# A change to a kernel

A Trainium2 kernel in raw Bass. Each change is traced through the code before it is run; then its result is given, and at the end why.

## The inputs

From the reference program:

~~~python
D_MODEL = 1024
BATCH = 1
SEQ = 512
DEPTH = 1
CHUNK = 64
Q_BLOCK = 128
EPS = 1e-6
NEG_INF = -1e30
N_ATTN_HEADS = 8
HEAD_DIM = D_MODEL // (2 * N_ATTN_HEADS)
V_HEAD_DIM = 2 * HEAD_DIM
QK_WIDTH = N_ATTN_HEADS * 2 * HEAD_DIM
ATTN_WIDTH = N_ATTN_HEADS * V_HEAD_DIM
D_RNN = (5 * D_MODEL) // 4
RNN_BLOCK = 64
N_RNN_BLOCKS = D_RNN // RNN_BLOCK
CONV_WIDTH = 4
RG_C = 8.0
N_BRANCH = 2
IN_SPLITS = (QK_WIDTH, 2 * QK_WIDTH, 2 * QK_WIDTH + ATTN_WIDTH,
             2 * QK_WIDTH + ATTN_WIDTH + D_RNN, 2 * QK_WIDTH + ATTN_WIDTH + 2 * D_RNN)
IN_COLS = 2 * QK_WIDTH + ATTN_WIDTH + 2 * D_RNN + N_BRANCH * D_MODEL
PEER_HEADS = 8
PEER_N_KEYS = 128
PEER_N_EXPERTS = PEER_N_KEYS ** 2
PEER_QDIM = 256
PEER_HALF = PEER_QDIM // 2
PEER_TOPK = 16
PEER_BLOCK = 128
MEM_LEN = 256
HEAD_DIM_2 = 64
ATTN_WIDTH_2 = D_MODEL // 2
N_Q_HEADS = ATTN_WIDTH_2 // HEAD_DIM_2
N_KV_HEADS = N_Q_HEADS // 4
Q_PER_KV = N_Q_HEADS // N_KV_HEADS
WINDOW = 128
BLOCK = 128
def setup_inputs(seed=0):
    out = dict(first_inputs(seed))
    for name, value in second_inputs(seed + 1).items():
        if name != "x":
            out[name + "_2"] = value
    return out
def setup_inputs(seed=0):
    import zlib
    import numpy as np
    out = dict(_drawn_inputs(seed))
    spreads = {}
    factors = {'b_gate': 4.836,
     'q_norm_g': 3.118,
     'k_norm_g': 2.879,
     'lambda_k2': 5.692,
     'subln_g': 2.781,
     'b_rg_a': 8.0,
     'b_rg_x': 8.0,
     'g_ffn1_2': 2.948,
     'g_mix_2': 3.229,
     'g_q_2': 8.0,
     'g_k_2': 8.0,
     'sinks_2': 200.0,
     'b_dw_2': 17.972,
     'g_conv_ln_2': 17.658,
     'b_conv_ln_2': 44.163,
     'g_mem_2': 8.0,
     'g_mq_2': 8.0,
     'g_mk_2': 8.0,
     'g_ffn2_2': 3.291}
    for name, (base, spread) in spreads.items():
        noise = np.random.default_rng([zlib.crc32(name.encode()), seed]).standard_normal(out[name].shape)
        drawn = base * np.exp(spread * noise) if base else spread * noise
        out[name] = jnp.asarray(drawn.astype(out[name].dtype))
    for name, factor in factors.items():
        out[name] = (out[name] * factor).astype(out[name].dtype)
    return out
~~~

## The kernel

This version passes the check below. Parts that the changes do not touch are left out, as marked.

~~~python
from contextlib import ExitStack
import concourse.bass as bass
from concourse import mybir
F32 = mybir.dt.float32
F32R = mybir.dt.float32r
BF16 = mybir.dt.bfloat16
U32 = mybir.dt.uint32
I32 = mybir.dt.int32
ALU = mybir.AluOpType
ACT = mybir.ActivationFunctionType
AX_X = mybir.AxisListType.X
T = 512
# ... lines 13 to 19 left out
def _cols():
    at = 0
    for name, n in (("norm1_g", 8), ("b_gate", 16), ("q_norm_g", 1), ("k_norm_g", 1), ("subln_g", 1),
# ... lines 23 to 26 left out
        PCOLS[name] = at
        at += n
    return at
NP = _cols()
C_ID, C_ONE, C_BLK, C_IOTA, C_PERM, C_MASK2, C_MASK1, C_INVF, C_EPS, C_EPS2, C_HPI, NC_ = (
# ... lines 32 to 37 stand in the diff
        if c < 10:
            u += [("w_in", x + c + i, 1024) for i in range(2) for x in (24, 34)]
        if 0 < c < 8:
# ... lines 41 to 49 left out
        u += [("w_in", h, 1024), ("w_in", 8 + h, 1024), ("w_in", 16 + h, 1024)]
        u += [("w_in", 44 + h, 1024)] * (h >= EARLY)
# ... lines 52 to 63 stand in the diff
    for f in ("1", "2"):
        if f == "2":
# ... lines 66 to 75 left out
class Signal:
    def __init__(self, sem, step=1):
        self.sem, self.step, self.n, self.at = sem, step, 0, {}
    def up(self, *names):
        self.n += self.step
        for name in names:
            self.at[name] = self.n
        return self.sem
class Blank:
    def then_inc(self, sem, n):
        return self
# ... lines 87 to 92 left out
class Waits:
    def __init__(self, eng, units):
        self.eng, self.seen, self.units, self.j = eng, {}, units, 0
    def wait_ge(self, signal, name):
        counting = not self.eng
        v = name if isinstance(name, int) else signal.at.get(name, 0) if counting else signal.at[name]
        if v > self.seen.get(id(signal), 0) and not counting:
            self.seen[id(signal)] = v
            self.eng.wait_ge(signal.sem, v)
    def unit(self, name, i):
        j = self.j
        assert self.units[j][:2] == (name, i), (self.units[j], name, i)
        self.j += 1
        return j
def f(ap):
    return ap.bitcast(F32)
# ... lines 109 to 161 left out
    for _ in side:
# ... lines 163 to 165 left out
def peer_order():
    out, s = [], 0
    def u(n):
        nonlocal s
        for _ in range(min(n, 1024 - s)):
            out.append(("u", s))
            s += 1
# ... lines 173 to 200 stand in the diff
    u(1024)
    return out
def mixer_order():
    out, queries, mem, held, bank, before, at = [], set(), set(), set(), {}, {0: "ug", 1: "u"}, 0
    state = {"scores": -1}
    def take(x):
        nonlocal at
# ... lines 208 to 212 left out
        bank[x] = (b, before[b])
        before[b] = x
# ... lines 215 to 217 left out
        for part in "abc":
# ... lines 219 to 275 left out
    for _ in q_proj(0):
# ... lines 277 to 296 left out
        for _ in g:
            pass
    return out, bank
def build(nc, a, out):
    with ExitStack() as ctx:
        signals = []
        def signal(name, step=1):
            signals.append(Signal(ctx.enter_context(nc.semaphore(name)), step))
            return signals[-1]
        base = 16512
        pos = [base]
        def at(name, cols, dt, offset=None, size=4):
            off = pos[0] if offset is None else offset
            t = nc.alloc_sbuf_tensor_at(name, [128, cols], dt, offset=off)
            if offset is None:
                pos[0] += (cols * size + 31) // 32 * 32
            return t, off
        NRAW, NW = 5, 5
        raw_t, _ = at("raw", NRAW * 1024, F32)
        whl_t, _ = at("whl", NW * 2048, F32R)
        X_t, _ = at("X", 4096, F32)
        H_t, h_off = at("H", 8192, F32R)
# ... lines 319 to 326 stand in the diff
        idb_t, _ = at("idb", 128, BF16, size=2)
        m2b_t, _ = at("m2b", 256, BF16, size=2)
        m1b_t, _ = at("m1b", 64, BF16, size=2)
# ... lines 330 to 337 stand in the diff
        def cst(c, n):
            return cst_t[:, c:c + n]
        def prm(name, i=0, n=1):
            return prm_t[:, PCOLS[name] + i:PCOLS[name] + i + n]
        ident, ones, blk, iota = cst(C_ID, 128), cst(C_ONE, 128), cst(C_BLK, 128), cst(C_IOTA, 128)
        perm, invf, eps, eps2, hpi = cst(C_PERM, 128), cst(C_INVF, 1), cst(C_EPS, 1), cst(C_EPS2, 1), cst(C_HPI, 1)
        def cut(ap, n, w=512):
            return [ap[:, w * k:w * k + w] for k in range(n)]
        X = cut(X_t, 8)
        Hh, Hl = cut(H_t, 8), cut(H_t[:, 4096:8192], 8)
        scr = cut(scr_t, 10)
# ... lines 349 to 354 stand in the diff
            return ST_t[:, o:o + n]
        def raw(j):
            return raw_t[:, j % NRAW * 1024:j % NRAW * 1024 + units[j][2]]
        def whi(j, o=0, n=None):
# ... lines 359 to 366 stand in the diff
        pos_in, mem_in = signal("positions_landed", 16), [signal(f"memory_landed{i}", 16) for i in range(4)]
        gate_out = [signal(f"gate_stored{i}", 16) for i in range(3)]
        gate_in = [signal(f"gate_landed{i}", 16) for i in range(4)]
        spilled = [signal(f"acts_stored{i}", 16) for i in range(3)]
        g_out = [signal(f"weights_of_experts_stored{i}", 16) for i in range(2)]
        ga_in = [signal(f"acts_and_weights_landed{i}", 16) for i in range(4)]
        x_out = signal("result_stored", 16)
# ... lines 374 to 386 left out
        small = [sm_t[:, 128 + 32 * i:160 + 32 * i] for i in range(4)]
        o_root = [scr[8]] * 7 + [scr[7]]
        mh, ml = cut(S_t[:, 8192:12288], 8), cut(S_t[:, 12288:16384], 8)
        qh, ql = [region(15360, 512), region(14336, 512)], [region(15872, 512), region(14848, 512)]
        vals = sm_t[:, 0:128].rearrange("p (c b k) -> p c b k", c=2, b=4)
        idxf = sm_t[:, 128:256].rearrange("p (c b k) -> p c b k", c=2, b=4)
        idxu = su_t[:, 0:128].rearrange("p (c b k) -> p c b k", c=2, b=4)
# ... lines 394 to 403 stand in the diff
            p %= 4
            return GA_t[:, 2048 * p:2048 * p + 1024], GA_t[:, 2048 * p + 1024:2048 * p + 2048]
# ... lines 406 to 424 left out
        choice = peer_order()
# ... lines 426 to 444 left out
        def tensor(eng, e):
            q = Waits(eng, units)
            def triple(o, lh, ll, h, l, start, stop):
                e.matmul(o, lh, h, start=start, stop=False, skip_group_check=True)
# ... lines 449 to 455 stand in the diff
                    last = triple(o[:, 0:n], whi(j)[:, c], wlo(j)[:, c], hh[k], hl[k],
                                  start and k == 0, stop and k == kk - 1)
                if k == kk - 1:
                    last.then_inc(prod.up(("w", j), done), 1)
            def two(j, outs, hh, hl, ready, done):
                for k in range(8):
# ... lines 462 to 468 stand in the diff
            def sums(tag, sq, b, lhs=ones):
                for k, s in enumerate(sq):
                    q.wait_ge(act, ("sq", tag, k))
                    last = e.matmul(b, lhs, s, start=k == 0, stop=k == len(sq) - 1, skip_group_check=True)
# ... lines 473 to 478 left out
            def first_half(m):
                j = q.unit("w_brr", 2 * m)
                q.wait_ge(act if m < 4 else dve, [("xr_raw", 8), ("xr_raw", 9), ("gelu", 8), ("gelu", 9)][m] if m < 4 else ("m", m - 4))
                linear(j, bank[m % 4], rh[0:5], rl[0:5], [("rnn", c) for c in range(5)], ("brr1", m), range(5), 5, stop=False)
            def rnn_products(pair):
# ... lines 484 to 490 stand in the diff
                    elif c > 7:
                        q.wait_ge(act, ("r_sig", c - 2))
                    triple(bank[b], whi(j, 0, 128), wlo(j, 0, 128), cvh[c % 4], cvl[c % 4], True, True).then_inc(
# ... lines 494 to 496 left out
                    triple(bank[b + 1], whi(j, 128, 128), wlo(j, 128, 128), cvh[c % 4], cvl[c % 4], True, True).then_inc(
# ... lines 498 to 532 left out
            def first_attention():
                for step in attention:
# ... lines 535 to 550 left out
                    elif what == "v0":
# ... lines 552 to 556 left out
                        e.matmul(bank[1], blk, qkf[i][0], start=True, stop=True, skip_group_check=True).then_inc(
# ... lines 558 to 584 left out
                    elif what == "scores":
# ... lines 586 to 595 left out
                        for c in range(2):
                            b, r, t = bank[2 + 2 * (n % 2) + c], slice(64 * c, 64 * c + 64), slice(128 * qb, 128 * qb + 128)
                            triple(b[:, 0:keys], q_h[r, t], q_l[r, t], k_h[r, 0:keys], k_l[r, 0:keys], True, False)
                            last = e.matmul(b[:, keys - 64:keys], idb_t[:, :], m1b_t[:, :], start=False, stop=True,
                                            skip_group_check=True)
# ... lines 601 to 623 left out
                    elif what == "last":
                        before = ("gate_raw", 7)
                        for o in step[1]:
                            q.wait_ge(act, before)
                            q.wait_ge(act, ("o_sq", o))
                            e.matmul(bank[1], ones, ohf[o], start=True, stop=True, skip_group_check=True).then_inc(
# ... lines 630 to 647 left out
            def experts():
# ... lines 649 to 652 left out
                for step in choice:
# ... lines 654 to 665 left out
                    elif what == "pq":
# ... lines 667 to 669 left out
                        if n == 0:
# ... lines 671 to 673 left out
                            two(j, (bank[2], bank[0]), Hh, Hl, h2, (("pq", 0), ("u", 0)))
                        else:
                            q.wait_ge(dve, ("pq", n - 1))
                            linear(j, bank[2], Hh, Hl, h2, ("pq", n))
                    elif what == "sk":
# ... lines 679 to 685 stand in the diff
                            t = slice(128 * b, 128 * b + 128)
                            last = triple(bank[3][:, t], qh[c][:, t], ql[c][:, t], whi(j), wlo(j), True, True)
                        last.then_inc(prod.up(("w", j), ("sk", n)), 1)
                    elif what == "over":
# ... lines 690 to 693 left out
                        if z:
                            q.wait_ge(dve, ("over", z - 1))
                        for b in range(4):
                            c = slice(128 * b, 128 * b + 128)
# ... lines 698 to 722 stand in the diff
                                    m = 4 * half + d
                                    if p == 0 and i == 0:
                                        if g:
# ... lines 726 to 733 stand in the diff
                                    if p == 3 and i == 1:
                                        last.then_inc(prod.up(("pv", g, m), *([("w", j)] if d == 3 else [])), 1)
# ... lines 736 to 767 left out
            def mixer():
# ... lines 769 to 780 left out
                e.matmul(bank[0], blk, khf, start=True, stop=True, skip_group_check=True).then_inc(prod.up("ks2"), 1)
                for c in range(2):
# ... lines 783 to 791 left out
                    if c == 0:
                        q.wait_ge(dve, ("glu", 0))
                        q.wait_ge(dve, "k2_scaled")
                        e.matmul(bank[1], perm, klf, start=True, stop=True, skip_group_check=True).then_inc(
# ... lines 796 to 806 left out
                for step in mixing:
# ... lines 808 to 854 left out
                    elif what == "scores":
# ... lines 856 to 865 left out
                        for c in range(2):
# ... lines 867 to 869 left out
                            if i < 4:
                                last = e.matmul(b[:, 0:keys], idb_t[:, :], m2b_t[:, 256 - keys:256], start=False, stop=True,
                                                skip_group_check=True)
# ... lines 873 to 916 left out
        def scalar(eng, e):
# ... lines 918 to 928 left out
            def copy(o, x):
                return e.activation(o, x, ACT.Copy)
            def split(upto):
                while hi_done[0] < min(upto, len(units)):
                    j = hi_done[0]
                    q.wait_ge(w_in[j % NRAW], 16 * (j // NRAW + 1))
                    q.wait_ge(prod, ("w", j - NW) if j >= NW else 0)
                    copy(whi(j), raw(j)).then_inc(w_hi.up(), 1)
                    hi_done[0] += 1
# ... lines 938 to 1027 left out
            def first_attention():
                for step in attention:
# ... lines 1030 to 1066 left out
                    elif what == "g1":
# ... lines 1068 to 1070 left out
                        copy(scr[9], bank[1]).then_inc(act.up(("gate_raw", h)), 1)
# ... lines 1072 to 1084 left out
                    elif what == "turn":
# ... lines 1086 to 1090 left out
                        copy(dts[n % 2][0][:, 0:keys], tbank[:, 0:keys]).then_inc(act.up(("turn_hi", n)), 1)
# ... lines 1092 to 1096 left out
                    elif what == "last":
# ... lines 1098 to 1100 left out
                        for o in step[1]:
                            q.wait_ge(dve, ("o_scaled", o))
                            copy(oh[o], olf[o]).then_inc(act.up(("o_hi", o)), 1)
            def merge():
                for m in range(8):
# ... lines 1106 to 1111 left out
                    copy(mh[m], s).then_inc(act.up(("merged_hi", m)), 1)
                for m in range(8):
                    weights("w_out", m)
            def experts():
                norm("2", X, lambda k: (dve, ("x", "1", k)), scr, scr[8], bank[7], Hh)
                for step in choice:
                    what = step[0]
                    if what == "u":
                        i, k = step[1] // 8, step[1] % 8
                        if k == 0 and i:
                            weights("pu", i)
                        if k == 7:
                            q.wait_ge(prod, ("u", i))
                            if i > 2:
                                q.wait_ge(spilled[i % 3], ("act", i - 3))
                            run(ACT.Gelu_apprx_tanh, scr[7 + i % 3], bank[i % 2]).then_inc(act.up(("acts", i)), 1)
                    elif what == "pq":
                        h, c = step[1:]
                        n = 2 * h + c
                        weights("w_pq", n)
                        if n == 0:
                            weights("pu", 0)
                        q.wait_ge(prod, ("pq", n))
                        q.wait_ge(prod, ("sk", n - 2) if n > 1 else ("out", 7))
                        copy(qh[c], bank[2]).then_inc(act.up(("pq_hi", n)), 1)
                    elif what == "sk":
                        weights("sk", 2 * step[1] + step[2])
# ... lines 1139 to 1152 stand in the diff
                        for p in range(4):
                            weights("pv", (2 * g + half) * 4 + p)
                            if half == 0 and g < 15:
                                acts(g + 1, (p,))
            def acts(g, ps=range(4)):
                for p in ps:
# ... lines 1159 to 1164 left out
                    copy(wac[g % 2][0][:, 1024 * p:1024 * p + 1024], ga(n)[1]).then_inc(act.up(("wact_hi", n)), 1)
            def ffn(tag):
# ... lines 1167 to 1170 left out
                for gi in range(4):
                    for i in range(FG[gi][0], sum(FG[gi])) if gi < 3 else ():
# ... lines 1173 to 1184 left out
                        copy(hid(i)[0], s).then_inc(act.up(("hid_hi", tag, i)), 1)
# ... lines 1186 to 1192 left out
            def before_mixer():
# ... lines 1194 to 1197 left out
                run(ACT.Sin, cs, scr[3], scale=-1.0, bias=hpi).then_inc(act.up("cos"), 1)
# ... lines 1199 to 1202 left out
            def mixer():
# ... lines 1204 to 1212 left out
                for c in range(2):
                    q.wait_ge(prod, ("mem", 2 + c))
                    copy(mvlf[c], bank[4 + c][:, 0:256]).then_inc(act.up(("mv_raw", c)), 1)
# ... lines 1216 to 1234 left out
                for step in mixing:
# ... lines 1236 to 1260 left out
                    elif what == "mparts":
# ... lines 1262 to 1265 left out
                        copy(mvh[c], bank[mixbank["mr", c][0]][:, 0:256]).then_inc(act.up(("mv_hi", c)), 1)
# ... lines 1267 to 1272 left out
                    elif what == "cend":
                        for c in range(2):
# ... lines 1275 to 1277 left out
                            copy(yh[4 + c], ylf[4 + c]).then_inc(act.up(("y_hi", 4 + c)), 1)
# ... lines 1279 to 1300 left out
                    elif what == "values":
# ... lines 1302 to 1305 left out
                        copy(ylf[row][64:128, t], obank[64:128, o + 128:o + 256]).then_inc(act.up(("mixed", n)), 1)
                        if n % 4 == 3:
                            q.wait_ge(act, ("mixed", n))
                            copy(yh[row], ylf[row]).then_inc(act.up(("y_hi", row)), 1)
# ... lines 1310 to 1318 left out
        def vector(eng, e):
            q, lo_done = Waits(eng, units), [0]
            def then(inst, *names):
                inst.then_inc(dve.up(*names), 1)
                q.wait_ge(dve, dve.n)
            def tt(o, x, y, op):
                return e.tensor_tensor(o, x, y, op)
            def ts(o, x, s1, op0, s2=None, op1=None):
                if op1 is None:
                    return e.tensor_scalar(o, x, s1, None, op0)
                return e.tensor_scalar(o, x, s1, s2, op0, op1)
            def stt(o, x, s, y, op0, op1):
                return e.scalar_tensor_tensor(out=o, in0=x, scalar=s, in1=y, op0=op0, op1=op1)
# ... lines 1332 to 1340 stand in the diff
                mid()
                for k in range(9):
# ... lines 1343 to 1345 left out
                    if k:
                        q.wait_ge(act, ("hhi", tag, k - 1))
                        tt(lo[k - 1], sq[k - 1], f(hi[k - 1]), ALU.subtract).then_inc(dve.up(("h", tag, k - 1)), 1)
            def gains(name):
                return [prm(name, k) for k in range(8)]
            def scalars():
# ... lines 1352 to 1356 left out
                e.tensor_reduce(sm_t[:, 1:2], sm_t[:, 192:256], AX_X, ALU.add).then_inc(dve.up("lambda_sums"), 1)
# ... lines 1358 to 1374 left out
                ts(nsp, sq[3], -8.0, ALU.mult).then_inc(dve.up("softplus"), 1)
            def conv4(c):
# ... lines 1377 to 1381 left out
                stt(cv, pad[i][:, 29:541], w[0], cv, ALU.mult, ALU.add).then_inc(dve.up(("conv", c)), 1)
                q.wait_ge(act, ("conv_hi", c))
                tt(cvl[c % 4], cv, f(cvh[c % 4]), ALU.subtract).then_inc(dve.up(("conv_parts", c)), 1)
            def rnn_gates(pair):
# ... lines 1386 to 1390 left out
                for c in pair:
                    m = scr[3 * (c % 2) + 2]
                    q.wait_ge(act, ("decay2", c))
                    stt(m, rhf[c], 1.0, m, ALU.add, ALU.mult).then_inc(dve.up(("mult2", c)), 1)
# ... lines 1395 to 1401 left out
                for c in pair:
                    q.wait_ge(act, ("rnn_hi", c))
                    tt(rl[c], rlf[c], f(rh[c]), ALU.subtract).then_inc(dve.up(("rnn", c)), 1)
# ... lines 1405 to 1526 left out
            def experts():
                norm("2", X, gains("norm2_g"), scr, scr[8], Hh, Hl)
                q.wait_ge(prod, ("out", 7))
                for step in choice:
# ... lines 1531 to 1534 left out
                    elif what == "pq":
# ... lines 1536 to 1541 left out
                        tt(ql[c], bank[2], f(qh[c]), ALU.subtract).then_inc(dve.up(("pq", n)), 1)
                    elif what == "sk":
# ... lines 1544 to 1546 left out
                        q.wait_ge(prod, ("sk", n))
# ... lines 1548 to 1576 left out
                    elif what == "soft":
                        t3, mxs = TS.rearrange("p (g k) -> p g k", k=16), sm_t[:, 0:32]
                        wide = mxs.unsqueeze(2).to_broadcast([128, 32, 16])
                        then(e.tensor_reduce(mxs, t3, AX_X, ALU.max))
                        tt(t3, t3, wide, ALU.subtract).then_inc(dve.up("shifted"), 1)
                        q.wait_ge(act, "shares")
                        then(e.tensor_reduce(mxs, t3, AX_X, ALU.add))
                        then(e.reciprocal(mxs, mxs))
                        then(tt(t3, t3, wide, ALU.mult), "soft")
# ... lines 1586 to 1604 stand in the diff
                        for p in range(4):
                            weights("pv", (2 * g + half) * 4 + p)
                            if half == 0 and g < 15:
                                acts(g + 1, (p,))
                        for d in range(4):
                            m = 4 * half + d
                            q.wait_ge(prod, ("pv", g, m))
                            tt(X[m], X[m], bank[m], ALU.add).then_inc(dve.up(("pv", g, m)), 1)
            def acts(g, ps=range(4)):
                for p in ps:
# ... lines 1615 to 1620 left out
                    tt(wac[g % 2][1][:, c], y, f(wac[g % 2][0][:, c]), ALU.subtract).then_inc(dve.up(("wact", g, p)), 1)
            def ffn(tag):
# ... lines 1623 to 1625 left out
                for gi in range(4):
                    for i in range(FG[gi][0], sum(FG[gi])) if gi < 3 else ():
# ... lines 1628 to 1634 left out
                        tt(hid(i)[1], s, f(hid(i)[0]), ALU.subtract).then_inc(dve.up(("hid", tag, i)), 1)
                    if gi:
                        for m in range(8):
                            weights("wd" + f_, (gi - 1) * 8 + m)
                            q.wait_ge(prod, ("down", tag, gi, m))
                            stt(X[m], bank[down_bank(gi, m)], 0.5, X[m], ALU.mult, ALU.add).then_inc(
# ... lines 1641 to 1662 left out
            def mixer():
# ... lines 1664 to 1686 left out
                for step in mixing:
# ... lines 1688 to 1720 left out
                    elif what == "ccentre":
                        q.wait_ge(prod, "csum1")
                        for c in range(2):
                            stt(ylf[4 + c], bank[mixbank["cs1"][0]], -1.0 / 256, ylf[4 + c], ALU.mult, ALU.add).then_inc(
                                dve.up(("c_centre", c)), 1)
                    elif what == "cend":
                        for c in range(2):
# ... lines 1728 to 1731 left out
                            tt(yl[4 + c], ylf[4 + c], f(yh[4 + c]), ALU.subtract).then_inc(dve.up(("y", 4 + c)), 1)
                    elif what == "scores":
# ... lines 1734 to 1741 left out
                        if largest_ is None:
                            ts(nm, mx, -0.125, ALU.mult).then_inc(dve.up(("mmax", n)), 1)
                        else:
                            then(stt(mx, mx, 0.125, largest_, ALU.mult, ALU.max))
                            then(ts(nm, mx, -1.0, ALU.mult), ("mmax", n))
                            tt(sink, largest_, nm, ALU.add).then_inc(dve.up(("sinks", n)), 1)
# ... lines 1748 to 1761 left out
                    elif what == "turn":
# ... lines 1763 to 1767 left out
                        tt(d[1], t[0], f(d[0]), ALU.subtract).then_inc(dve.up(("mturned", n)), 1)
                    elif what == "values" and step[1] % 4 == 3:
                        row = mix_row(step[1])
                        q.wait_ge(act, ("y_hi", row))
                        tt(yl[row], ylf[row], f(yh[row]), ALU.subtract).then_inc(dve.up(("y", row)), 1)
                for m in range(8):
                    weights("w_out2", m)
                    q.wait_ge(prod, ("out2", m))
                    tt(X[m], X[m], bank[m % 2], ALU.add).then_inc(dve.up(("x", "4", m)), 1)
            def by_position(x, b, turned, sin_done, done):
                s = scr[9]
                q.wait_ge(prod, turned)
                tt(s, b, cos_t[:, 512:1024], ALU.mult).then_inc(dve.up(sin_done), 1)
                tt(x, x, cos_t[:, 0:512], ALU.mult).then_inc(dve.up(), 1)
                q.wait_ge(dve, dve.n)
                tt(x, x, s, ALU.add).then_inc(dve.up(done), 1)
# ... lines 1784 to 1786 left out
            experts()
            ffn("3")
# ... lines 1789 to 1805 stand in the diff
            e.tensor_scalar(y, pad[1][:, 32:544], wd2[1][30], prm("b_dw_2", 1), ALU.mult, ALU.add).then_inc(pool.up(), 1)
            for j in range(30):
                z = scr[6 + j % 2]
                e.tensor_scalar(z, pad[1][:, 2 + j:514 + j], wd2[1][j], 0.0, ALU.mult, ALU.add).then_inc(pool.up(), 1)
                q.wait_ge(pool, pool.n)
                e.tensor_tensor(y, y, z, ALU.add).then_inc(pool.up(("cv", j)), 1)
        def sync(eng, e):
            q, loaded = Waits(eng, units), [0]
            def load(upto):
                while loaded[0] < min(upto, len(units)):
# ... lines 1816 to 1822 stand in the diff
                load(q.unit(name, i) + NW - 1 + NRAW)
            def load_x(name):
# ... lines 1825 to 1891 left out
            def load_ga(p):
                x, y = ga(p)
                if p < 4:
                    for i in range(2):
                        q.wait_ge(g_out[i], ("g", 6 + i))
# ... lines 1897 to 1904 left out
            def experts():
                for step in choice:
                    what = step[0]
                    if what == "u":
                        i, k = step[1] // 8, step[1] % 8
                        if k == 0 and i:
                            weights("pu", i)
                        if k == 7:
                            q.wait_ge(act, ("acts", i))
                            e.dma_start(ad[i, :, :], scr[7 + i % 3]).then_inc(spilled[i % 3].up(("act", i)), 16)
                    elif what == "pq":
                        weights("w_pq", 2 * step[1] + step[2])
                        if step[1:] == (0, 0):
                            weights("pu", 0)
                    elif what == "sk":
# ... lines 1920 to 1926 stand in the diff
                        for p in range(4):
                            load_ga(p)
                for p in range(4):
                    load_ga(4 + p)
                for g in range(16):
                    for half in range(2):
                        for p in range(4):
                            weights("pv", (2 * g + half) * 4 + p)
                            if half == 0 and g < 14:
                                load_ga(4 * (g + 2) + p)
# ... lines 1937 to 1982 left out
        def _(eng):
            sync(eng, eng)
        @block.scalar
        def _(eng):
            scalar(eng, eng)
        @block.vector
        def _(eng):
            vector(eng, eng)
        @block.gpsimd
        def _(eng):
            gpsimd(eng, eng)
        @block.tensor
        def _(eng):
# ... lines 1996 to 2027 left out
    d["w_pq"] = tiles(z["w_peer_q"][0])
# ... lines 2029 to 2093 left out
~~~

## The check

Each version is built for the chip and then run in the instruction-level simulator with its race detector on. The run must end, and the outputs must be finite and agree with the reference within bounds. A version can fail by a data race, a semaphore race, a deadlock, NaN or inf, wrong values, a read of memory that it has not written, or a refusal by the build. The simulator fills memory that was never written with NaN and refuses most reads of bytes that still belong to an earlier tile. The race detector takes semaphore waits and drains, with what follows from them, as order. Queue order serves between TensorE's matmuls and transposes, except in the row-tile case below; on another engine it does not order a compute instruction's write after an earlier compute instruction's read, whatever the distance. It also counts as data races, when nothing orders them, two engines on one PSUM bank and 32-partition quadrant, reads included; two matmuls from different row tiles of one tiling mode into one bank and quadrant; and two Pool instructions in which different Q7 cores both read or both write the same 16 partitions, the cores being counted from each operand's start partition. A wait on an engine's compute instruction covers its earlier compute instructions. Most reads of SBUF or PSUM bytes last written under another tensor's name are refused, padding included.

## Change 1, to the kernel above

~~~diff
--- before.py
+++ after.py
@@ -32,6 +32,9 @@
     0, 128, 256, 384, 512, 640, 896, 960, 961, 962, 963, 964)
 FG = [(0, 8), (8, 8), (16, 6)]
 EARLY = 0
+def pool_makes_low(unit):
+    name, i, _ = unit
+    return name == "w_pq" or name == "pu" and (i < 48 or i < 120 and i % 4 == 0)
 def unit_order():
     u = []
     for c in range(0, 12, 2):
@@ -52,12 +55,13 @@
     for m in range(8):
         u += [("w_bra", m, 1024)]
     u += [("w_out", m, 1024) for m in range(8)]
-    U = [("pu", i, 1024) for i in range(128)]
-    for j in range(16):
-        u += [("w_pq", j, 1024), U.pop(0), U.pop(0), ("sk", j, 128), U.pop(0)]
-        if j % 2:
-            u += [U.pop(0) for _ in range(4)]
-    u += U
+    for step in peer_order():
+        if step[0] == "pq":
+            u += [("w_pq", 2 * step[1] + step[2], 1024)] + [("pu", 0, 1024)] * (step[1:] == (0, 0))
+        elif step[0] == "sk":
+            u += [("sk", 2 * step[1] + step[2], 128)]
+        elif step[0] == "u" and step[1] % 8 == 0 and step[1]:
+            u += [("pu", step[1] // 8, 1024)]
     for g in range(16):
         for half in range(2):
             u += [("pv", (g * 2 + half) * 4 + p, 1024) for p in range(4)]
@@ -173,28 +177,27 @@
     for h in range(8):
         for c in range(2):
             out.append(("pq", h, c))
-            u(16)
+            u(7 if c else 9)
             out.append(("sk", h, c))
-            u(8)
+            u(5 if c else 3)
         for step in (("cand", h), ("best", h), ("pick", h, 0), ("pick", h, 1)):
             out.append(step)
-            u(8)
+            u(6)
     out.append(("soft",))
     u(20)
     for z in range(3):
         out.append(("over", z))
         u(6)
     left = 8 * (128 - s // 8 - 9)
-    for q in range(3):
+    for q in range(2):
         out.append(("rows", q))
     for q in range(128):
-        if q + 3 < 128:
-            out.append(("rows", q + 3))
-        for k in range(4 * q, 4 * q + 4):
-            out.append(("g", k))
-            if k % 4 == 3 and q:
-                out.append(("put", q - 1))
-            u((k + 1) * left // 512 - k * left // 512)
+        if 0 < q < 127:
+            out.append(("rows", q + 1))
+        out.append(("g", q))
+        if q:
+            out.append(("put", q - 1))
+        u((q + 1) * left // 128 - q * left // 128)
     out.append(("put", 127))
     u(8 * (124 - s // 8))
     out.append(("ga",))
@@ -319,8 +322,11 @@
         GA_t, _ = at("GA", 8192, F32, offset=h_off)
         S_t, s_off = at("S", 16384, F32R)
         ST_t, _ = at("ST", 16384, F32, offset=s_off)
-        scr_t, _ = at("scr", 10 * 512, F32)
-        pad_t, _ = at("pad", 2 * 544, F32)
+        scr_t, scr_off = at("scr", 10 * 512, F32)
+        share_t, _ = at("share", 2048, F32R, offset=scr_off + 4 * 1536)
+        high_t, _ = at("high", 512, F32R, offset=scr_off + 4 * 1024)
+        pad_t, pad_off = at("pad", 2 * 544, F32)
+        hot_t, _ = at("hot", 2 * 544, F32R, offset=pad_off)
         cst_t, _ = at("cst", NC_, F32)
         prm_t, _ = at("prm", NP, F32)
         cos_t, _ = at("rope", 1024, F32)
@@ -330,8 +336,8 @@
         sm_t, _ = at("sm", 256, F32)
         su_t, _ = at("su", 256, U32)
         assert pos[0] <= nc.sbuf_usable_end
-        pb = [ctx.enter_context(nc.psum_tensor(f"pb{i}", [128, 512], F32)) for i in range(8)]
-        bank = [pb[i][:, :] for i in range(8)]
+        pb_t = ctx.enter_context(nc.psum_tensor("pb", [128, 4096], F32))
+        bank = [pb_t[:, 512 * i:512 * i + 512] for i in range(8)]
         gd = nc.dram_tensor("gd", [128, 128, 512], F32).ap()
         ad = nc.dram_tensor("ad", [128, 128, 512], F32).ap()
         gates = nc.dram_tensor("gates", [16, 128, 512], F32).ap()
@@ -349,6 +355,7 @@
         pad = cut(pad_t, 2, 544)
         ST = ST_t[:, :]
         units = unit_order()
+        unit_at = {u[:2]: j for j, u in enumerate(units)}
         def region(o, n):
             return S_t[:, o:o + n]
         def regionf(o, n):
@@ -359,8 +366,11 @@
             return whl_t[:, j % NW * 2048 + o:j % NW * 2048 + o + (n or units[j][2])]
         def wlo(j, o=0, n=None):
             return whi(j, 1024 + o, n or units[j][2])
+        def low(j):
+            return pool_lo if pool_makes_low(units[j]) else w_lo, ("low", j)
         prod, act, dve, pool = signal("pe_products"), signal("act_results"), signal("dve_results"), signal("pool_results")
         w_hi, w_lo = signal("weight_high_parts"), signal("weight_low_parts")
+        pool_lo = signal("weight_low_parts_of_pool")
         w_in = [signal(f"weights_landed{i}", 16) for i in range(NRAW)]
         x_in = [signal(f"x_landed{i}", 16) for i in range(4)]
         cst_in, prm_in, lam_in = signal("constants_landed", 16), signal("parameters_landed", 16), signal("lambdas_landed", 16)
@@ -394,10 +404,18 @@
         posu, pt = su_t[:, 128:192], su_t[:, 192:256]
         I1, I2, TS = scr[0], scr[1], scr[2]
         I1v, I2v, TSv = (z.rearrange("p (b h k) -> p b h k", b=4, h=8) for z in (I1, I2, TS))
-        hot1 = scr[3:7]
-        hot2 = [pad[0][:, 0:512], pad[1][:, 0:512], cos_t[:, 0:512], cos_t[:, 512:1024]]
+        hot1 = [cos_t[:, 384 * i:384 * i + 384] for i in range(2)]
+        hot2 = [hot_t[:, 544 * i:544 * i + 512] for i in range(2)]
+        share = cut(share_t, 2, 1024)
+        lows = [cos_t[:, 768:1024], sm_t[:, 0:256]]
         stage = [ST[:, 8192 * i:8192 * i + 8192].rearrange("p (i t) -> p i t", i=128) for i in range(2)]
-        gbank = [4, 5, 2, 3]
+        gbank = [4, 6, 2]
+        def hot_share(n, u, part):
+            return share[n % 2][:, 256 * u + 128 * part:256 * u + 128 * part + 128]
+        def high_share(k):
+            return f(high_t[:, k:k + 1])
+        def low_share(k):
+            return lows[k // 256][:, k % 256:k % 256 + 1]
         def ga(p):
             if p < 4:
                 return ST_t[:, 8192 + 2048 * p:9216 + 2048 * p], ST_t[:, 9216 + 2048 * p:10240 + 2048 * p]
@@ -449,7 +467,7 @@
                 e.matmul(o, lh, l, start=False, stop=False, skip_group_check=True)
                 return e.matmul(o, ll, h, start=False, stop=stop, skip_group_check=True)
             def linear(j, o, hh, hl, ready, done, ks=range(8), kk=8, n=T, start=True, stop=True):
-                q.wait_ge(w_lo, j + 1)
+                q.wait_ge(*low(j))
                 for k in ks:
                     q.wait_ge(dve, ready[k])
                     c = slice(128 * k, 128 * k + 128)
@@ -462,7 +480,7 @@
                     q.wait_ge(dve, ready[k])
                     c = slice(128 * k, 128 * k + 128)
                     for i in range(2):
-                        q.wait_ge(w_lo, j + i + 1)
+                        q.wait_ge(*low(j + i))
                         last = triple(outs[i], whi(j + i)[:, c], wlo(j + i)[:, c], hh[k], hl[k], k == 0, k == 7)
                         if k == 7:
                             last.then_inc(prod.up(("w", j + i), done[i]), 1)
@@ -484,7 +502,7 @@
                 for c in pair:
                     j = q.unit("w_rg", c)
                     b = 4 + 2 * (c % 2)
-                    q.wait_ge(w_lo, j + 1)
+                    q.wait_ge(*low(j))
                     q.wait_ge(dve, ("conv_parts", c))
                     if c < 6:
                         q.wait_ge(act, ("rgate", c))
@@ -679,7 +697,7 @@
                         h, c = step[1:]
                         n = 2 * h + c
                         j = q.unit("sk", n)
-                        q.wait_ge(w_lo, j + 1)
+                        q.wait_ge(*low(j))
                         q.wait_ge(dve, ("pq", n))
                         q.wait_ge(dve, ("top", n - 1) if n else ("bra", 7))
                         for b in range(4):
@@ -698,25 +716,22 @@
                             last = e.transpose(bank[6][:, c], (I1, I2, TS)[z][:, c], ident)
                         last.then_inc(prod.up(("over", z)), 1)
                     elif what == "g":
-                        k, n = step[1], step[1] // 4
-                        c = slice(128 * (k % 4), 128 * (k % 4) + 128)
-                        b = bank[gbank[n % 4]]
-                        if k % 4 == 0 and n > 3:
-                            q.wait_ge(act, ("put", n - 4))
-                        elif k == 0:
-                            q.wait_ge(dve, ("top", 15))
-                        if n % 4 < 3:
-                            q.wait_ge(pool, ("hot1", k))
-                        q.wait_ge(dve, ("hot2", k))
-                        last = e.matmul(b[:, c], hot2[n % 4][:, c], hot1[n % 4][:, c], start=True, stop=True, skip_group_check=True)
-                        if k % 4 == 3:
-                            last.then_inc(prod.up(("g", n)), 1)
+                        n = step[1]
+                        b = gbank[n % 3]
+                        q.wait_ge(dve, ("put", n - 3) if n > 2 else ("top", 15))
+                        q.wait_ge(dve, ("hot2", n))
+                        q.wait_ge(act, ("share", n))
+                        for u in range(4):
+                            last = e.matmul(bank[b + u // 2][:, 256 * (u % 2):256 * (u % 2) + 256],
+                                            hot2[n % 2][:, 128 * u:128 * u + 128], share[n % 2][:, 256 * u:256 * u + 256],
+                                            start=True, stop=True, skip_group_check=True)
+                        last.then_inc(prod.up(("g", n)), 1)
                 for g in range(16):
                     w = wac[g % 2]
                     for half in range(2):
                         for p in range(4):
                             j = q.unit("pv", (2 * g + half) * 4 + p)
-                            q.wait_ge(w_lo, j + 1)
+                            q.wait_ge(*low(j))
                             q.wait_ge(dve, ("wact", g, p))
                             for i in range(2):
                                 for d in range(4):
@@ -726,8 +741,7 @@
                                             q.wait_ge(dve, ("pv", g - 1, m))
                                         else:
                                             q.wait_ge(act, ("acts", 127))
-                                            q.wait_ge(act, ("put", 127))
-                                            q.wait_ge(dve, ("over", 2))
+                                            q.wait_ge(dve, ("put", 127))
                                     r = slice(1024 * p + 512 * i, 1024 * p + 512 * i + 512)
                                     last = triple(bank[m], whi(j, 512 * i + 128 * d, 128), wlo(j, 512 * i + 128 * d, 128),
                                                   w[0][:, r], w[1][:, r], p == 0 and i == 0, p == 3 and i == 1)
@@ -1139,14 +1153,22 @@
                     elif what == "soft":
                         q.wait_ge(dve, "shifted")
                         run(ACT.Exp, TS, TS).then_inc(act.up("shares"), 1)
-                    elif what == "put":
+                    elif step == ("over", 2):
+                        q.wait_ge(prod, ("over", 2))
+                        copy(high_t[:, :], bank[6]).then_inc(act.up("share_hi"), 1)
+                    elif what == "rows":
                         n = step[1]
-                        g = n % 16
-                        q.wait_ge(prod, ("g", n))
-                        if g == 0 and n > 31:
-                            q.wait_ge(g_out[n // 16 % 2], ("g", n // 16 - 2))
-                        copy(stage[n // 16 % 2][:, :, 4 * g:4 * g + 4].rearrange("p i u -> p u i"),
-                             bank[gbank[n % 4]].rearrange("p (u i) -> p u i", u=4)).then_inc(act.up(("put", n)), 1)
+                        if n > 1:
+                            q.wait_ge(prod, ("g", n - 2))
+                        else:
+                            q.wait_ge(dve, ("over", 2))
+                        q.wait_ge(pool, ("hot1", n))
+                        q.wait_ge(act, "share_hi")
+                        for u in range(3):
+                            for part in range(2):
+                                s = (high_share, low_share)[part](4 * n + u)
+                                last = e.activation(hot_share(n, u, part), hot1[n % 2][:, 128 * u:128 * u + 128], ACT.Copy, scale=s)
+                        last.then_inc(act.up(("share", n)), 1)
                 acts(0)
                 for g in range(16):
                     for half in range(2):
@@ -1332,9 +1354,11 @@
             def split(upto):
                 while lo_done[0] < min(upto, len(units)):
                     j = lo_done[0]
+                    lo_done[0] += 1
+                    if pool_makes_low(units[j]):
+                        continue
                     q.wait_ge(w_hi, j + 1)
-                    tt(wlo(j), raw(j), f(whi(j)), ALU.subtract).then_inc(w_lo.up(), 1)
-                    lo_done[0] += 1
+                    tt(wlo(j), raw(j), f(whi(j)), ALU.subtract).then_inc(w_lo.up(("low", j)), 1)
             def weights(name, i):
                 split(q.unit(name, i) + NW - 1)
             def norm(tag, xs, gains, sq, r, hi, lo, mid=lambda: None):
@@ -1586,19 +1610,33 @@
                     elif what == "over":
                         z = step[1]
                         q.wait_ge(prod, ("over", z))
-                        then(e.tensor_copy((I1, I2, TS)[z], bank[6]), ("over", z))
+                        if z < 2:
+                            then(e.tensor_copy((I1, I2)[z], bank[6]), ("over", z))
+                        else:
+                            q.wait_ge(act, "share_hi")
+                            for i in range(2):
+                                last = tt(lows[i], bank[6][:, 256 * i:256 * i + 256], f(high_t[:, 256 * i:256 * i + 256]), ALU.subtract)
+                            then(last, ("over", 2))
                     elif what == "rows":
                         n = step[1]
-                        o1, o2 = hot1[n % 4], hot2[n % 4]
-                        if n > 3:
-                            q.wait_ge(prod, ("g", n - 4))
-                        if n % 4 == 3:
-                            tt(o1.rearrange("p (u i) -> p u i", u=4), iota.unsqueeze(1).to_broadcast([128, 4, 128]),
-                               I1[:, 4 * n:4 * n + 4].unsqueeze(2).to_broadcast([128, 4, 128]), ALU.is_equal)
-                        for k in range(4 * n, 4 * n + 4):
-                            c = slice(128 * (k % 4), 128 * (k % 4) + 128)
-                            ts(o2[:, c], iota, I2[:, k:k + 1], ALU.is_equal, TS[:, k:k + 1], ALU.mult).then_inc(
-                                dve.up(("hot2", k)), 1)
+                        if n > 1:
+                            q.wait_ge(prod, ("g", n - 2))
+                        tt(hot2[n % 2].rearrange("p (u i) -> p u i", u=4), iota.unsqueeze(1).to_broadcast([128, 4, 128]),
+                           I2[:, 4 * n:4 * n + 4].unsqueeze(2).to_broadcast([128, 4, 128]), ALU.is_equal)
+                        k = 4 * n + 3
+                        ts(hot_share(n, 3, 0), iota, I1[:, k:k + 1], ALU.is_equal, high_share(k), ALU.mult)
+                        ts(hot_share(n, 3, 1), iota, I1[:, k:k + 1], ALU.is_equal, low_share(k), ALU.mult).then_inc(
+                            dve.up(("hot2", n)), 1)
+                    elif what == "put":
+                        n = step[1]
+                        g = n % 16
+                        q.wait_ge(prod, ("g", n))
+                        if g == 0 and n > 31:
+                            q.wait_ge(g_out[n // 16 % 2], ("g", n // 16 - 2))
+                        b = 512 * gbank[n % 3]
+                        e.tensor_reduce(stage[n // 16 % 2][:, :, 4 * g:4 * g + 4].rearrange("p i u -> p u i"),
+                                        pb_t[:, b:b + 1024].rearrange("p (u e i) -> p u i e", u=4, e=2), AX_X, ALU.add
+                                        ).then_inc(dve.up(("put", n)), 1)
                 acts(0)
                 for g in range(16):
                     for half in range(2):
@@ -1789,17 +1827,32 @@
             mixer()
             ffn("5")
         def gpsimd(eng, e):
-            q = Waits(eng, units)
+            q, lo_done = Waits(eng, units), [0]
+            def split(upto):
+                while lo_done[0] < min(upto, len(units)):
+                    j = lo_done[0]
+                    lo_done[0] += 1
+                    if pool_makes_low(units[j]):
+                        q.wait_ge(w_hi, j + 1)
+                        e.tensor_tensor(wlo(j), raw(j), f(whi(j)), ALU.subtract).then_inc(pool_lo.up(("low", j)), 1)
+            def experts():
+                for step in choice:
+                    what = step[0]
+                    if what == "pq":
+                        split(unit_at["w_pq", 2 * step[1] + step[2]] + NW - 1)
+                    elif what == "u" and step[1] % 8 == 0 and step[1]:
+                        split(unit_at["pu", step[1] // 8] + NW - 1)
+                    elif what == "rows":
+                        n = step[1]
+                        q.wait_ge(dve, ("over", 1))
+                        if n > 1:
+                            q.wait_ge(act, ("share", n - 2))
+                        for u in range(3):
+                            last = e.tensor_scalar(hot1[n % 2][:, 128 * u:128 * u + 128], iota,
+                                                   I1[:, 4 * n + u:4 * n + u + 1], None, ALU.is_equal)
+                        last.then_inc(pool.up(("hot1", n)), 1)
             q.wait_ge(cst_in, "cst")
-            for n in range(128):
-                if n % 4 < 3:
-                    q.wait_ge(dve, ("over", 2))
-                    if n > 3:
-                        q.wait_ge(prod, ("g", n - 4))
-                    for k in range(4 * n, 4 * n + 4):
-                        c = slice(128 * (k % 4), 128 * (k % 4) + 128)
-                        e.tensor_scalar(hot1[n % 4][:, c], iota, I1[:, k:k + 1], None, ALU.is_equal).then_inc(
-                            pool.up(("hot1", k)), 1)
+            experts()
             q.wait_ge(dve, ("glu", 1))
             q.wait_ge(prod, ("mem", 3))
             y = ylf[5]
@@ -1816,7 +1869,7 @@
                     j = loaded[0]
                     name, i, n = units[j]
                     if j >= NRAW:
-                        q.wait_ge(w_lo, j - NRAW + 1)
+                        q.wait_ge(*low(j - NRAW))
                     e.dma_start(raw(j), a[name][i, :, 0:n]).then_inc(w_in[j % NRAW].up(), 16)
                     loaded[0] += 1
             def weights(name, i):
@@ -1920,7 +1973,7 @@
                         weights("sk", 2 * step[1] + step[2])
                     elif what == "put" and step[1] % 16 == 15:
                         b = step[1] // 16
-                        q.wait_ge(act, ("put", step[1]))
+                        q.wait_ge(dve, ("put", step[1]))
                         e.dma_start(gd[:, :, 64 * b:64 * b + 64].rearrange("i p t -> p i t"), stage[b % 2]).then_inc(
                             g_out[b % 2].up(("g", b)), 16)
                     elif what == "ga":
~~~

### Trace

1. The hunks in order.
- `pool_makes_low`: picks all `w_pq` units and some `pu` units.
- `unit_order`: expert units now follow `peer_order()`.
- `peer_order`: new `u` counts, one "g" step per n, "rows" two ahead at the start.
- SBUF aliases, all F32R: `share_t` over scr[3..6], `high_t` over scr[2] (TS), `hot_t` over `pad_t`.
- PSUM: one tensor `pb` [128, 4096] replaces eight.
- `unit_at`, `low(j)`, semaphore `pool_lo`.
- `hot1` (2×384 of `cos_t`), `hot2` (`hot_t`), `share`, `lows` (`cos_t[:, 768:1024]`, `sm_t`), `gbank = [4, 6, 2]`.
- TensorE: `w_lo` waits become `low(j)`; "g" is four 256-column matmuls into two banks; the "pv" waits change.
- ScalarE: "put" goes; `high_t` copy and "rows" scaling come.
- VectorE: `split` skips Pool units; new "over", "rows", "put".
- GpSimd: new `split` and `experts`.
- Sync: `low(j - NRAW)`, and "put" waits on `dve`.

2. Unit order. Each h takes 9+3+7+5+24 = 48 `u` steps, 384 in all. With 20 and 18 more, s = 422, `s // 8` = 52, `left` = 536, s = 958. `u(8 * (124 - 119))` gives 998 and `u(1024)` ends at 1024. All 128 `pu` units appear, `pu` 0 right after `w_pq` 0 as `two(j, ...)` needs. The engines and `unit_order` walk the same list.

3. Step order in the loop: rows0, rows1, g0, rows2, g1, put0, rows3, g2, put1, up to rows127, g126, put125, g127, put126, put127. Can the waits form a cycle? Rows n waits `("g", n - 2)`, g n waits rows n and `("put", n - 3)`, put n waits g n, Pool rows n waits `("share", n - 2)`. Each target is an earlier step. Each `split` reaches only j + 3 and waits on the load, on `("w", j - NW)` or on the high part. No cycle appears in the printed lines.

4. Raw slot reuse. Sync reloads slot j % 5 after `low(j - NRAW)`. The low maker, Pool or VectorE, waited `w_hi, j + 1`, so both readers of the slot are done. `wlo(j)` is overwritten after ScalarE waited `("w", j - NW)`, and the `w_hi` wait carries that order to Pool. Every Pool unit is reached: `pu` 0 falls under `unit_at["w_pq", 0] + 4`, and each other one under its own step.

5. Pool against Pool. All operands start at partition 0 with 128 partitions, so each core keeps its own 16. `hot1[n % 2]` is rewritten after `("share", n - 2)`, which is ScalarE's last read of it. Are the first writes into `cos_t[:, 0:768]` ordered? They follow `("over", 1)`, which lies after the layer's attention. The passing version overwrote `cos_t` too; the lines that refill it for the mixer are left out.

6. The ("over", 2) step. TensorE reads TS, transposes into bank 6, and raises `("over", 2)`. ScalarE waits on that, then writes `high_t` over TS and reads bank 6. VectorE waits `"share_hi"` before reading bank 6, so the two readers of the bank are in turn. `lows[1]` overwrites `sm_t[:, 0:256]`, where `mxs` was last read under `then(..., "soft")`, a waited instruction. ScalarE reads `lows` as scale after `("over", 2)` of `dve` for n = 0 and 1, and that wait stays seen. It also waits `"share_hi"` on itself. This chain is closed.

7. Names. `high_t` is written as `high_t` and read through `f(high_t...)`. `share` and `hot2` are written and read under their new names. Columns: ScalarE writes u = 0..2 (0..767), VectorE writes u = 3 (768..1023), so all 1024 read by the matmuls are written. After the experts, are scr[2..6] and `pad_t` read before a rewrite under their own names? `pad[1][:, 2 + j:514 + j]` in the mixer reads the lead columns of the pad. The passing `hot2` overwrote `pad[i][:, 0:512]`, so any lead zeros had to be rewritten after it there. Columns 512..543 are not written by `hot_t`. The rewriting lines are left out.

8. PSUM banks of "g". n % 3 = 0 uses banks 4 and 5, 1 uses 6 and 7, 2 uses 2 and 3. The `u` products use banks 0 and 1.
- g0 waits `("top", 15)` and `("hot2", 0)`.
- g1 writes bank 6, last read by VectorE at over 2, before `("hot2", 1)`, and by ScalarE before `("share", 1)`. Bank 7 was read by ScalarE in `norm("2", ...)`, also earlier than `("share", 1)`.
- g2 writes bank 2 (read at `pq_hi` and `("pq", 15)`) and bank 3 (read before `("top", 15)`); the waits on later instructions cover both.
- g n waits `("put", n - 3)`, the reader of the same pair.
While put n reads its pair, TensorE writes another pair or banks 0/1. No two engines meet on a bank.

9. Two `start=True` matmuls share a bank: u = 0 writes columns 0..255 and u = 1 columns 256..511. The Trainium skill, "PSUM — Partial Sum Buffer", states that `first_mm` clears bits and not data. Each group is a single matmul and nothing accumulates later, so both halves stay.

10. Values. Output block u holds hot2_uᵀ·[high | low], layout (u, e, i). The reduce view `"p (u e i) -> p u i e"` with u = 4, e = 2, i = 128 sums the two parts, and writes `stage` as before. One-hot times the high part is already representable in F32R, so the sum rebuilds TS up to rounding of the low part. `low_share(k)` takes `lows[k // 256]`, matching `bank[6][:, 256 * i:...]`; for k = 511 this is `sm_t[:, 255]`. The roles I2 (stationary) and I1 (moving) are unchanged.

11. Operand legality. The reduce reads two banks in one instruction; the Trainium skill, "Advanced Engine Details and Errata", says trn2 allows that. F32R matmul operands are written as F32R by ScalarE and VectorE. Both pointer scalars in `ts(hot_share...)` are fp32. Pool writes `wlo(j)`, an F32R output, where before only VectorE did. The Trainium skill does not say whether GpSimd may write F32R, so this stays open as a build risk. Pool touches no PSUM. SBUF use does not grow, and one semaphore is added.

12. Removed waits. "pv" for g = 0 lost `("put", 127)` of `act` and `("over", 2)`; `("put", 127)` of `dve` covers all earlier VectorE reads of banks 2..7, and `("acts", 127)` covers banks 0 and 1. `stage` reuse keeps `g_out ("g", n // 16 - 2)`, now on VectorE. The same columns are rewritten only 32 steps later, behind that wait. `share[n % 2]` and `hot2[n % 2]` are rewritten on both engines after `("g", n - 2)`.

13. Weighing. No printed line gives a certain fault. What remains open is Pool's F32R write and the stale-name question in left-out lines. The riskiest new access is g n rewriting a bank pair that VectorE reduces, closed by `q.wait_ge(dve, ("put", n - 3) if n > 2 else ("top", 15))`. The forecast is that the version passes.

Verdict before the run: it passes the check (chance of passing: 66 in 100).

### Result

The version passed the check. It also gave the right result on a Trainium2 chip.

## Why change 1 passed

A near version read memory that it had not written, or went out of bounds:

~~~text
RuntimeError: Attempt to read data for sbuf tensor scr_56 (id: 13) accessed memory that's potentially conflicting with
  - high_58 (line 313, 
~~~

From that version to this one:

~~~diff
--- before.py
+++ after.py
@@ -413,4 +413,6 @@
         def hot_share(n, u, part):
             return share[n % 2][:, 256 * u + 128 * part:256 * u + 128 * part + 128]
+        def high_share(k):
+            return f(high_t[:, k:k + 1])
         def low_share(k):
             return lows[k // 256][:, k % 256:k % 256 + 1]
@@ -1165,5 +1167,5 @@
                         for u in range(3):
                             for part in range(2):
-                                s = low_share(4 * n + u) if part else TS[:, 4 * n + u:4 * n + u + 1]
+                                s = (high_share, low_share)[part](4 * n + u)
                                 last = e.activation(hot_share(n, u, part), hot1[n % 2][:, 128 * u:128 * u + 128], ACT.Copy, scale=s)
                         last.then_inc(act.up(("share", n)), 1)
@@ -1614,5 +1616,5 @@
                             q.wait_ge(act, "share_hi")
                             for i in range(2):
-                                last = tt(lows[i], bank[6][:, 256 * i:256 * i + 256], TS[:, 256 * i:256 * i + 256], ALU.subtract)
+                                last = tt(lows[i], bank[6][:, 256 * i:256 * i + 256], f(high_t[:, 256 * i:256 * i + 256]), ALU.subtract)
                             then(last, ("over", 2))
                     elif what == "rows":
@@ -1623,5 +1625,5 @@
                            I2[:, 4 * n:4 * n + 4].unsqueeze(2).to_broadcast([128, 4, 128]), ALU.is_equal)
                         k = 4 * n + 3
-                        ts(hot_share(n, 3, 0), iota, I1[:, k:k + 1], ALU.is_equal, TS[:, k:k + 1], ALU.mult)
+                        ts(hot_share(n, 3, 0), iota, I1[:, k:k + 1], ALU.is_equal, high_share(k), ALU.mult)
                         ts(hot_share(n, 3, 1), iota, I1[:, k:k + 1], ALU.is_equal, low_share(k), ALU.mult).then_inc(
                             dve.up(("hot2", n)), 1)
@@ -1838,7 +1840,7 @@
                     what = step[0]
                     if what == "pq":
-                        split(unit_at["w_pq", 2 * step[1] + step[2]] + NW)
+                        split(unit_at["w_pq", 2 * step[1] + step[2]] + NW - 1)
                     elif what == "u" and step[1] % 8 == 0 and step[1]:
-                        split(unit_at["pu", step[1] // 8] + NW)
+                        split(unit_at["pu", step[1] // 8] + NW - 1)
                     elif what == "rows":
                         n = step[1]
~~~

The weak place is the alias `high_t`, laid at `scr_off + 4 * 1024`. That is column 1024 of `scr_t`, so it covers `scr[2]`, which is `TS`. At `("over", 2)` ScalarE runs `copy(high_t[:, :], bank[6])`, and from then on those bytes were last written under the name `high`. The check states the rule: most reads of bytes last written under another tensor's name are refused.

This version reads the high parts only through `high_t`: `f(high_t[:, 256 * i:256 * i + 256])` in VectorE's subtraction, and `high_share(k)`, which returns `f(high_t[:, k:k + 1])`, in the "rows" steps of both engines.

The near version read the same bytes as `TS[...]` in three places. Its message names the two tensors, `scr_56` read against `high_58`, and not the instruction. The first read is likely `tt(lows[i], bank[6][...], TS[...], ALU.subtract)`: ScalarE's "rows" waits on `dve, ("over", 2)`, which that subtraction raises, and VectorE's "rows" comes later in its queue.

The addresses and the `"share_hi"` waits are the same in both forms, so the near version's reads would likely return the same values on a chip (not run). The diff also shortens GpSimd's two `split` calls from `+ NW` to `+ NW - 1`; the message does not concern those lines, and the runs shown do not say whether that change was needed.

The trace in hindsight. The forecast was right. Step 7 decided it: "`high_t` is written as `high_t` and read through `f(high_t...)`". The counts of step 2 hold (384, 422, 536, 958, 998, 1024).

Step 13 ranked the PSUM pair reuse as riskiest; the near version failed on the `high_t` name.

Steps 5 and 7 left the refill of `cos_t`, `scr` and `pad_t` to left-out lines, and step 8 took the reads of banks 3 and 7 from left-out lines. The pass shows no stale-name read after the experts. The build and the chip run settle step 11's doubt: GpSimd's F32R write of `wlo(j)` was accepted and the result was right.

To carry over. When a change lays a new `alloc_sbuf_tensor_at` alias over an existing buffer and writes through it, find every later read of those bytes, scalar and scale operands included, and check that it uses the alias, with a bitcast where another dtype is needed, until the old name writes them again.
